# A change to a kernel

A Trainium2 kernel in Tile for eight cores. Each change is traced through the code before it is run; then its result is given, and at the end why.

## The inputs

From the reference program:

~~~python
D_MODEL = 1024
BATCH = 1
SEQ = 256
DEPTH = 2
D_MIX = D_MODEL
LRU_WIDTH = D_MIX // 2
LRU_BLOCKS = 8
LRU_BLOCK_W = LRU_WIDTH // LRU_BLOCKS
LRU_C = 8.0
CONV_WIDTH = 4
CONV_PAD = (CONV_WIDTH // 2, CONV_WIDTH - 1 - CONV_WIDTH // 2)
N_HEADS = 8
N_KV_HEADS = 2
KV_GROUP = N_HEADS // N_KV_HEADS
HEAD_DIM = (D_MIX - LRU_WIDTH) // N_HEADS
ATT_WIDTH = N_HEADS * HEAD_DIM
KV_WIDTH = N_KV_HEADS * HEAD_DIM
WINDOW = 128
BLOCK = 128
N_BUCKETS = 32
MAX_DISTANCE = 128
D_FF = ((8 * D_MODEL // 3 + 255) // 256) * 256
FFN_RES = 0.5
EPS = 1e-6
NEG_INF = -1e30
D_IN = 2 * LRU_WIDTH + ATT_WIDTH + 2 * KV_WIDTH
SPLITS = (LRU_WIDTH, 2 * LRU_WIDTH, 2 * LRU_WIDTH + ATT_WIDTH, 2 * LRU_WIDTH + ATT_WIDTH + KV_WIDTH)
kernel_name = 'hymba_style_rglru_swa_macaron_encoder'
~~~

The reference program's inputs, by name, type and shape, before any split over the cores:

~~~text
x: bfloat16 [1, 256, 1024]
ffn1_norm: bfloat16 [2, 1024]
ffn1_w_gate: bfloat16 [2, 1024, 2816]
ffn1_w_up: bfloat16 [2, 1024, 2816]
ffn1_w_down: bfloat16 [2, 2816, 1024]
mix_norm: bfloat16 [2, 1024]
w_in: bfloat16 [2, 1024, 1792]
conv_w: bfloat16 [2, 4, 512]
conv_b: bfloat16 [2, 512]
lru_w_a: bfloat16 [2, 2, 8, 64, 64]
lru_b_a: bfloat16 [2, 2, 512]
lru_w_x: bfloat16 [2, 2, 8, 64, 64]
lru_b_x: bfloat16 [2, 2, 512]
lru_lambda: bfloat16 [2, 2, 512]
attn_sink: bfloat16 [2, 8]
rel_bias: bfloat16 [32, 8]
lru_out_norm: bfloat16 [2, 512]
attn_out_norm: bfloat16 [2, 512]
w_out: bfloat16 [2, 1024, 1024]
ffn2_norm: bfloat16 [2, 1024]
ffn2_w_gate: bfloat16 [2, 1024, 2816]
ffn2_w_up: bfloat16 [2, 1024, 2816]
ffn2_w_down: bfloat16 [2, 2816, 1024]
final_norm: bfloat16 [1024]
~~~

## The kernel

This version passes the check below.

~~~python
import math
import numpy as np
import ml_dtypes
from concourse import mybir, bass
AF = mybir.ActivationFunctionType
OP = mybir.AluOpType
BF = mybir.dt.bfloat16
F32 = mybir.dt.float32
AXX = mybir.AxisListType.X
ET = mybir.EngineType
CORES = ("core_a", "core_b", "hbm")
EPS = 1e-6
NEG = -1e30
def input_shard_spec():
    last2 = (None, CORES)
    last3 = (None, None, CORES)
    return {
        "ffn1_w_gate": last3, "ffn1_w_up": last3, "ffn1_w_down": last3,
        "ffn2_w_gate": last3, "ffn2_w_up": last3, "ffn2_w_down": last3,
        "w_out": last3,
        "mix_norm": last2, "ffn2_norm": last2, "final_norm": (CORES,),
        "conv_w": last3, "conv_b": last2,
        "lru_w_a": (None, None, CORES, None, None), "lru_w_x": (None, None, CORES, None, None),
        "lru_b_a": last3, "lru_b_x": last3, "lru_lambda": last3,
        "attn_sink": last2, "rel_bias": last2,
    }
def bias_table():
    d = np.arange(512) - 255
    n = np.abs(d)
    nf = np.maximum(n, 1).astype(np.float32)
    large = 8 + (np.log(nf / np.float32(8)) / np.float32(math.log(16)) * np.float32(8)).astype(np.int32)
    large = np.minimum(large, 15)
    bucket = (d > 0).astype(np.int32) * 16 + np.where(n < 8, n, large)
    tab = np.zeros((33, 512), np.float32)
    ok = n <= 128
    tab[bucket[ok], np.arange(512)[ok]] = 1.0
    tab[32, ~ok] = NEG
    return tab.astype(ml_dtypes.bfloat16)
def kernel(tc, ins, outs):
    nc = tc.nc
    out = outs[0]
    GROUPS = [list(range(8))]
    V, S, P, T = nc.vector, nc.scalar, nc.gpsimd, nc.tensor
    tab_dram = nc.inline_tensor(bias_table(), name="bias_tab")
    skew = nc.dram_tensor("skew_scratch", [128, 512], BF)
    pid = nc.sync.partition_id()
    pcol = nc.sync.snap(pid * 64)
    kcol = nc.sync.snap((pid // 4) * 64)
    fcol = nc.sync.snap(pid * 128)
    with tc.sbuf_pool(name="const", bufs=1) as cp, tc.sbuf_pool(name="tmp", bufs=2) as tp, \
            tc.sbuf_pool(name="mix", bufs=1) as mp, \
            tc.psum_pool(name="psg", bufs=4) as pg4, \
            tc.psum_pool(name="psq", bufs=2) as pq2, tc.psum_pool(name="psd", bufs=2) as pd2, \
            tc.manual_schedule(engines={ET.PE, ET.Activation, ET.DVE, ET.Pool, ET.SP}):
        def ps(pool, dt=F32):
            return pool.tile([128, 512] if dt == F32 else [128, 1024], dt, name="ps", tag="ps")
        def ctile(shape, dt, name):
            return cp.tile(shape, dt, name=name)
        xd = {e: [ctile([128, 8, 128], BF, f"xd{e}_{n}") for n in range(2)] for e in (1, 2, 3, 4, 5, 6)}
        sd = {e: [ctile([128, 8, 1], F32, f"sd{e}_{n}") for n in range(2)] for e in (1, 2, 3, 4, 5, 6)}
        hd = {f: [ctile([128 if c < 2 else 96, 8, 128], BF, f"hd{f}_{n}_{c}") for n in range(2) for c in range(3)] for f in range(2)}
        yd = [ctile([128, 8, 256], BF, f"yd{l}") for l in range(2)]
        ysd = [[ctile([128, 8, 2], F32, f"ysd{l}{j}") for j in range(2)] for l in range(2)]
        shared = [t[:] for d in (xd, sd, hd) for v in d.values() for t in v] + [t[:] for t in yd + ysd[0] + ysd[1]]
        def dep(a, b):
            tc.add_manual_dep(a.ins, b.ins.name, mybir.DependencyInfo(mybir.DependencyClass.Sync, mybir.DependencyReason.DATA), reason="load window")
        def load(dst, src, after=None, eng=None):
            d = (eng or nc.sync).dma_start(out=dst, in_=src)
            if after is not None:
                dep(d, after)
        xf = ctile([128, 2, 1024], BF, "xf")
        g0row = ctile([8, 128], BF, "g0row")
        lamr = ctile([2, 128], BF, "lamr")
        rows = ctile([15, 128], BF, "rows")
        goro = ctile([16, 128], BF, "goro")
        brow = ctile([1, 2, 128], BF, "brow")
        mg = ctile([65, 2, 2, 5, 128], BF, "mg")
        frow = ctile([1, 128], BF, "frow")
        srow = ctile([1, 2], BF, "srow")
        rb = ctile([33, 1], BF, "rb")
        tab = ctile([33, 512], BF, "tab")
        wab = ctile([64, 2, 2, 128], BF, "wab")
        xo = ctile([128, 2, 128], BF, "xo")
        xin = ins["x"][0].rearrange("(n p) d -> p n d", p=128)
        V.memset(rows[:], 0.0)
        load(xf[:, 0, :], xin[:, 0, :])
        load(lamr[:].rearrange("l (d c) -> l d c", d=2), ins["lru_lambda"][:, :, :])
        load(g0row[:], ins["ffn1_norm"][0].rearrange("(k p) -> k p", p=128))
        load(xf[:, 1, :], xin[:, 1, :])
        small = [(rows[0:2, :], ins["mix_norm"][:, :]), (rows[2:4, :], ins["ffn2_norm"][:, :]),
                 (goro[:, 0:64], ins["attn_out_norm"].rearrange("l (r c) -> (l r) c", c=64)),
                 (goro[:, 64:128], ins["lru_out_norm"].rearrange("l (r c) -> (l r) c", c=64)),
                 (rows[5:6, 0:64], ins["conv_b"][0:1, :]), (rows[10:11, 0:64], ins["conv_b"][1:2, :]),
                 (rows[6:10, 0:64], ins["conv_w"][0]), (rows[11:15, 0:64], ins["conv_w"][1]),
                 (rb[0:32, :], ins["rel_bias"][:, :])]
        small2 = [(brow[:, :, 0:64], ins["conv_b"].rearrange("(o l) c -> o l c", o=1)),
                  (brow[:, :, 64:128], ins["conv_b"].rearrange("(o l) c -> o l c", o=1)),
                  (mg[64:65, :, 0, 0, :].rearrange("o l (d c) -> o l d c", d=2), ins["lru_b_a"].rearrange("(o l) d c -> o l d c", o=1)),
                  (mg[64:65, :, 1, 0, :].rearrange("o l (d c) -> o l d c", d=2), ins["lru_b_x"].rearrange("(o l) d c -> o l d c", o=1)),
                  (frow[:], ins["final_norm"].rearrange("(o f) -> o f", o=1)),
                  (srow[:], ins["attn_sink"].rearrange("l o -> o l"))]
        wgu, wd0, wd1 = {}, {}, {}
        for f in range(4):
            wgu[f] = ctile([128, 8, 2, 352], BF, f"wgu{f}")
            wd0[f] = ctile([128, 8, 256], BF, f"wd0{f}")
            wd1[f] = ctile([96, 8, 128], BF, f"wd1{f}")
        FN = [("ffn1", 0), ("ffn2", 0), ("ffn1", 1), ("ffn2", 1)]
        def load_gu1(f, k0, k1, j, after=None):
            pre, l = FN[f]
            nm = ("_w_gate", "_w_up")[j]
            load(wgu[f][:, k0:k1, j, :], ins[pre + nm][l].rearrange("(k p) f -> p k f", p=128)[:, k0:k1, :], after)
        def load_gu(f, k0, k1, after=None):
            for j in range(2):
                load_gu1(f, k0, k1, j, after)
        def load_d(f, after=None, parts=(0, 1)):
            pre, l = FN[f]
            d = ins[pre + "_w_down"][l].rearrange("(r i) f -> r i f", r=8)
            for r0 in (0, 4):
                if 0 in parts:
                    load(wd0[f][:, r0:r0 + 4], d[r0:r0 + 4, 0:256, :].rearrange("r (p m) f -> p r (m f)", m=2), after)
            for r0 in (0, 4):
                if 1 in parts:
                    load(wd1[f][:, r0:r0 + 4], d[r0:r0 + 4, 256:352, :].rearrange("r p f -> p r f"), after)
        win = {l: ctile([128, 8, 5, 64], BF, f"win{l}") for l in range(2)}
        wo = {l: ctile([128, 8, 128], BF, f"wo{l}") for l in range(2)}
        def load_win(l, js, after=None):
            w = ins["w_in"][l]
            a = w[:, 0:1536].rearrange("(k p) (j c) -> p k j c", p=128, c=512)
            b = w[:, 1536:1792].rearrange("(k p) (j c) -> p k j c", p=128, c=128)
            for j in js:
                src = a[:, :, j, bass.ds(pcol, 64)] if j < 3 else b[:, :, j - 3, bass.ds(kcol, 64)]
                load(win[l][:, :, j, :], src, after)
        def load_wo(l, after=None):
            o = ins["w_out"][l]
            load(wo[l][64:128], o[0:512, :].rearrange("(r p) f -> p r f", p=64), after)
            load(wo[l][0:64], o[512:1024, :].rearrange("(r p) f -> p r f", p=64), after)
        pre0, l0 = FN[0]
        d0 = ins[pre0 + "_w_down"][l0].rearrange("(r i) f -> r i f", r=8)
        big = [(wd0[0][:, r0:r0 + 4], d0[r0:r0 + 4, 0:256, :].rearrange("r (p m) f -> p r (m f)", m=2)) for r0 in (0, 4)]
        big += [(wd1[0][:, r0:r0 + 4], d0[r0:r0 + 4, 256:352, :].rearrange("r p f -> p r f")) for r0 in (0, 4)]
        load_gu(0, 0, 2)
        load_gu(0, 2, 5)
        load_gu(0, 5, 8)
        for a in big:
            load(*a)
        load(tab[:], tab_dram[:, :])
        load(xo[:], xin[:, :, bass.ds(fcol, 128)])
        load(rows[4:5, :], ins["ffn1_norm"][1:2, bass.ds(fcol, 128)])
        load(wab[:, 0].rearrange("c l (d j) -> c l d j", d=2), ins["lru_w_a"].rearrange("l d o c j -> (o c) l d j"))
        load(wab[:, 1].rearrange("c l (d j) -> c l d j", d=2), ins["lru_w_x"].rearrange("l d o c j -> (o c) l d j"))
        load_win(0, range(3))
        wrm = ctile([128, 512], BF, "wrm")
        V.memset(wrm[:], 0.0)
        ident_f = ctile([128, 128], F32, "ident_f")
        P.memset(ident_f[:], 0.0)
        P.affine_select(out=ident_f[:], in_=ident_f[:], compare_op=OP.not_equal, fill=1.0, base=0,
                        pattern=[[-1, 128]], channel_multiplier=1)
        ident = ctile([128, 128], BF, "ident")
        V.tensor_copy(ident[:], ident_f[:])
        ones_b = ctile([65, 256], BF, "ones_b")
        V.memset(ones_b[:], 1.0)
        one_c = ctile([128, 1], BF, "one_c")
        V.memset(one_c[:], 1.0)
        nhalf = ctile([128, 2], F32, "nhalf")
        V.memset(nhalf[:], -0.5)
        selF = ctile([128, 128], BF, "selF")
        selR = ctile([128, 128], BF, "selR")
        P.memset(selF[:], 0.0)
        P.memset(selR[:], 0.0)
        P.tensor_scalar(out=selF[0:64, 64:128], in0=ident[0:64, 0:64], scalar1=0.5, scalar2=1.0, op0=OP.mult, op1=OP.mult)
        P.tensor_scalar(out=selR[64:128, 64:128], in0=ident[64:128, 64:128], scalar1=0.5, scalar2=1.0, op0=OP.mult, op1=OP.mult)
        P.memset(rb[32:33, :], 1.0)
        xp = ctile([64, 259], BF, "xp")
        P.memset(xp[:], 0.0)
        for a in small + small2[:4]:
            load(*a, eng=nc.gpsimd)
        dact = ctile([1, 2], F32, "dact")
        V.memset(dact[:], 0.5)
        def preload(func):
            S.activation(out=dact[:, 1:2], in_=dact[:, 0:1], func=func)
        preload(AF.Exp)
        def warm(k, pool=None):
            pw = ps(pool or pq2)
            for i in range(k):
                T.matmul(pw[:], lhsT=wrm[:, 0:128], rhs=wrm[:], start=True, stop=True)
        warm(7)
        s_half = ctile([128, 2], F32, "s_half")
        pgt = ps(pd2, BF)
        T.transpose(pgt[:, 8:10], lamr[:], ident[0:2, 0:2])
        T.transpose(pgt[:, 0:8], g0row[:], ident[0:8, 0:8])
        gl0 = ctile([128, 10], F32, "gl0")
        V.tensor_copy(gl0[:], pgt[:, 0:10])
        lam = gl0[:, 8:10]
        al = ctile([128, 2], F32, "al")
        ml = ctile([128, 2], F32, "ml")
        V.tensor_scalar(out=ml[:], in0=lam, scalar1=-1.0, scalar2=0.0, op0=OP.mult, op1=OP.max)
        V.scalar_tensor_tensor(out=al[:], in0=ml[:], scalar=2.0, in1=lam, op0=OP.mult, op1=OP.add)
        el = ctile([128, 2], F32, "el")
        S.activation(out=el[:], in_=al[:], func=AF.Exp, scale=-1.0)
        xT0 = ctile([128, 8, 2, 128], BF, "xT0")
        def xt0(k):
            px = ps(pd2 if k % 2 else pq2, BF)
            for n in range(2):
                T.transpose(px[:, n * 128:(n + 1) * 128], xf[:, n, k * 128:(k + 1) * 128], ident[:])
            src = px[:, 0:256].rearrange("p (n t) -> p n t", n=2)
            if k in (5, 7):
                S.activation(out=xT0[:, k], in_=src, func=AF.Copy, scale=gl0[:, k:k + 1])
            else:
                V.tensor_scalar(out=xT0[:, k], in0=src, scalar1=gl0[:, k:k + 1], scalar2=None, op0=OP.mult)
        rstd = {}
        def make_rstd(e, n, v):
            r = ctile([128, 1], F32, f"rstd{e}_{n}")
            P.tensor_tensor(out=r[:], in0=v[:], in1=nhalf[:, 0:1], op=OP.pow)
            rstd[e, n] = r
        junk, junk2 = (ctile([128, 1024], BF, f"junk{i}") for i in range(2))
        def first_rstd():
            ss = [ctile([128, 1], F32, f"ss0{n}") for n in range(2)]
            S.activation(out=junk[:], in_=xf[:, 0, :], func=AF.Square, accum_out=ss[0][:])
            preload(AF.Silu)
            V.scalar_tensor_tensor(out=junk2[:], in0=xf[:, 1, :], scalar=1.0, in1=xf[:, 1, :], op0=OP.mult, op1=OP.mult, accum_out=ss[1][:])
            for n in range(2):
                v = tp.tile([128, 1], F32, name="v")
                V.tensor_scalar(out=v[:], in0=ss[n][:], scalar1=1.0 / 1024, scalar2=EPS, op0=OP.mult, op1=OP.add)
                make_rstd(0, n, v)
        col = ctile([128, 15], F32, "col")
        hg = ctile([128, 5], F32, "hg")
        gco = ctile([128, 16], BF, "gco")
        epsc = ctile([128, 1], F32, "epsc")
        V.memset(epsc[:], EPS)
        cdiag = ctile([64, 2, 4, 64], BF, "cdiag")
        gfin = ctile([128, 128], F32, "gfin")
        bias = ctile([128, 2, 258], BF, "bias")
        sinkc = ctile([128, 2], F32, "sinkc")
        GI = {1: 0, 2: 2, 3: 4, 4: 1, 5: 3}
        xres, xg = [None, None], [None, None]
        pcs = []
        def cols_mm():
            pc = ps(pd2, BF)
            pcs.append(pc)
            T.transpose(pc[:, 0:15], rows[:], ident[0:15, 0:15])
            T.transpose(pc[:, 272:288], goro[:], ident[0:16, 0:16])
            for n in range(2):
                T.transpose(pc[:, 16 + n * 128:144 + n * 128], xo[:, n, :], ident[:])
        def setup_cols():
            V.scalar_tensor_tensor(out=s_half[:], in0=ml[:], scalar=1.0, in1=el[:], op0=OP.mult, op1=OP.add)
            V.tensor_scalar(out=s_half[:], in0=s_half[:], scalar1=-4.0, scalar2=None, op0=OP.mult)
            pc = pcs[0]
            V.tensor_copy(col[:], pc[:, 0:15])
            V.tensor_scalar(out=hg[:], in0=col[:, 0:5], scalar1=0.5, scalar2=None, op0=OP.mult)
            V.tensor_copy(gco[:], pc[:, 272:288])
            px = pc[:, 16:272]
            for n in range(2):
                xres[n] = tp.tile([128, 128], F32, name=f"xr{n}")
                V.tensor_copy(xres[n][:], px[:, n * 128:(n + 1) * 128])
        def taps(out, mat, c, n, eng):
            w = out.shape[-1]
            eng.tensor_tensor(out=out, in0=mat.unsqueeze(1).to_broadcast([64, n, w]), in1=col[0:64, c:c + n].unsqueeze(2).to_broadcast([64, n, w]), op=OP.mult)
        def setup_conv(l):
            taps(cdiag[:, l], ident[0:64, 0:64], 6 + 5 * l, 4, P)
            taps(mg[0:64, l, 0], wab[:, 0, l, :], 5 + 5 * l, 5, P)
        def setup_conv2(l, eng):
            taps(mg[0:64, l, 1], wab[:, 1, l, :], 5 + 5 * l, 5, eng)
        rbb = ctile([33, 128], BF, "rbb")
        bv = ctile([128, 512], BF, "bv")
        pbs = []
        def bias_row():
            V.tensor_copy(rbb[:], rb[:, 0:1].to_broadcast([33, 128]))
        def bias_mm():
            pb = ps(pd2)
            pbs.append(pb)
            T.matmul(pb[:], lhsT=rbb[:], rhs=tab[:], start=True, stop=True)
        def bias_out(between):
            S.activation(out=bv[:], in_=pbs[0][:], func=AF.Copy)
            load(skew[:, :], bv[:])
            between()
            load(bias[:, :, 0:256], bass.AP(skew[:, :].tensor, 255, [[511, 128], [-128, 2], [1, 256]]))
        def set_sink(l):
            V.tensor_copy(bias[:, :, 256:257], sinkc[:, l:l + 1].to_broadcast([128, 2]).unsqueeze(2))
        def setup_rows():
            pb = ps(pq2)
            T.matmul(pb[:, 0:128], lhsT=ones_b[0:1, 0:128], rhs=frow[:], start=True, stop=True)
            T.matmul(pb[:, 128:130], lhsT=ones_b[0:1, 0:128], rhs=srow[:], start=True, stop=True)
            V.tensor_copy(gfin[:], pb[:, 0:128])
            V.tensor_copy(sinkc[:], pb[:, 128:130])
            set_sink(0)
        with tc.collective(replica_groups=GROUPS, shared_outs=shared, sems=64) as cc:
            used = [0]
            pend, late = [], []
            def flush():
                while pend:
                    pend.pop(0)()
            def bcast(dst, src, pat):
                i = used[0]
                used[0] += 1
                cc.remote_dma_broadcast_einops(dst, src, remote_sem=cc.sems[i], repeat=pat)
                cc.wait_inc(cc.sems[i], 16, acquire=[dst])
            def rr(e, n):
                if e == 0:
                    return
                v = tp.tile([128, 1], F32, name="v")
                jk = tp.tile([128, 8], F32, name="jk")
                V.tensor_scalar(out=jk[:], in0=sd[e][n][:, :, 0], scalar1=1.0 / 1024, scalar2=EPS,
                                op0=OP.mult, op1=OP.add, accum_out=v[:])
                make_rstd(e, n, v)
            pub, hooks = {}, {}
            def set_xg(e, n):
                if e in GI:
                    xg[n] = tp.tile([128, 128], F32, name=f"xg{n}")
                    P.tensor_scalar(out=xg[n][:], in0=xres[n][:], scalar1=col[:, GI[e]:GI[e] + 1], scalar2=1.0, op0=OP.mult, op1=OP.mult)
            def publish(e, n, p, half):
                xs = tp.tile([128, 128], BF, name="xs")
                g = (hg if half else col)[:, GI[e]:GI[e] + 1]
                pub[e, n] = V.scalar_tensor_tensor(out=xs[:], in0=p, scalar=g, in1=xg[n][:], op0=OP.mult, op1=OP.add)
                bcast(xd[e][n][:], xs[:], "R p t -> S p R t")
                xn = tp.tile([128, 128], F32, name=f"xr{n}")
                V.scalar_tensor_tensor(out=xn[:], in0=p, scalar=0.5 if half else 1.0, in1=xres[n][:], op0=OP.mult, op1=OP.add)
                xres[n] = xn
                sq = tp.tile([128, 128], BF, name="sqx")
                S.activation(out=sq[:], in_=xn[:], func=AF.Square)
                def rest():
                    pss = ps(pq2)
                    T.matmul(pss[:, 0:1], lhsT=sq[:], rhs=one_c[:], start=True, stop=True)
                    ssc = tp.tile([128, 1], F32, name="ssc")
                    c = V.tensor_copy(ssc[:], pss[:, 0:1])
                    if (e, n) in hooks:
                        hooks[e, n](c)
                    bcast(sd[e][n][:], ssc[:].rearrange("p (o f) -> p o f", o=1)[:, 0, :], "R p f -> S p R f")
                    set_xg(e + 1, n)
                return rest
            def publish_final(n, p):
                xn = tp.tile([128, 128], F32, name=f"xr{n}")
                V.scalar_tensor_tensor(out=xn[:], in0=p, scalar=0.5, in1=xtok[n][:], op0=OP.mult, op1=OP.add)
                ssc = tp.tile([128, 1], F32, name="ssc")
                jq = tp.tile([128, 128], BF, name="jq")
                S.activation(out=jq[:], in_=xn[:], func=AF.Square, accum_out=ssc[:])
                xs = tp.tile([128, 128], BF, name="xs")
                V.tensor_tensor(out=xs[:], in0=xn[:], in1=gfin[:], op=OP.mult)
                bcast(sd[6][n][:], ssc[:].rearrange("p (o f) -> p o f", o=1)[:, 0, :], "R p f -> S p R f")
                bcast(xd[6][n][:], xs[:], "R p t -> S p R t")
            xtok = {}
            def make_xtok():
                for n in range(2):
                    pt = ps(pq2)
                    T.transpose(pt[:, 0:128], xres[n][:], ident_f[:])
                    xtok[n] = ctile([128, 128], F32, f"xtok{n}")
                    S.activation(out=xtok[n][:], in_=pt[:, 0:128], func=AF.Copy)
            def xT(e, n, k):
                return xT0[:, k, n, :] if e == 0 else xd[e][n][:, k, :]
            def ffn(f, e, early=None, last=None):
                w = wgu[f]
                tokmaj = f == 3
                pm, hh = {}, {}
                WD = (128, 128, 96)
                def reg(n, c):
                    if e > 0:
                        return pm[n, c][:, 0:2 * WD[c]]
                    p = pm[n, c % 2]
                    return p[:, 0:256] if c < 2 else p[:, 256:448]
                def mm(n, c, k):
                    rhs = w[:, k, :, 256:352] if c == 2 else w[:, k, :, c:256:2]
                    T.matmul(reg(n, c), lhsT=xT(e, n, k), rhs=rhs, start=(k == 0 and e > 0), stop=(k == 7), skip_group_check=(e == 0))
                def ev(n, c):
                    r = rstd[e, n][:]
                    W = WD[c]
                    s = tp.tile([128, W], BF, name=f"s{c}")
                    hh[n, c] = tp.tile([128, W], BF, name=f"h{c}")
                    p = reg(n, c)
                    S.activation(out=s[:], in_=p[:, 0:W], func=AF.Silu, scale=r)
                    V.scalar_tensor_tensor(out=hh[n, c][:], in0=p[:, W:2 * W], scalar=r, in1=s[:], op0=OP.mult, op1=OP.mult)
                def tr(n, c):
                    W = 128 if c < 2 else 96
                    q = ps(pq2, BF)
                    T.transpose(q[0:W, 0:128], hh[n, c][:], ident[:])
                    hs = tp.tile([W, 128], BF, name=f"hs{c}")
                    i = V.tensor_copy(hs[:], q[0:W, 0:128])
                    bcast(hd[f % 2][n * 3 + c][:], hs[:], "R p t -> S p R t")
                    return i
                pdn = {}
                def dn(n, c, r0=0, r1=8):
                    for R in range(r0, r1):
                        a, b = hd[f % 2][n * 3 + c][:, R, :], wd1[f][:, R, :] if c == 2 else wd0[f][:, R, c * 128:(c + 1) * 128]
                        if not tokmaj:
                            a, b = b, a
                        T.matmul(pdn[n][:, 0:128], lhsT=a, rhs=b, start=(c == 0 and R == 0), stop=(c == 2 and R == 7))
                def fin(n):
                    if tokmaj:
                        publish_final(n, pdn[n][:, 0:128])
                        return None
                    return publish(e + 1, n, pdn[n][:, 0:128], True)
                rr(e, 0)
                for n in range(2):
                    for b in range(3 if e > 0 else 2):
                        pm[n, b] = ps(pd2 if b == 2 else pg4)
                if e == 0:
                    for b in pm.values():
                        T.matmul(b[:], lhsT=wrm[:, 0:128], rhs=wrm[:], start=True, stop=False, skip_group_check=True)
                    for k in range(8):
                        xt0(k)
                    S.activation(out=el[:], in_=el[:], func=AF.Ln, bias=1.0)
                    first_rstd()
                    for a in small2[4:]:
                        load(*a, eng=nc.gpsimd)
                    bias_row()
                    for n, ks_ in ((0, (0, 1)), (1, (0, 1)), (0, (2, 3, 4)), (1, (2, 3)), (0, (5, 6, 7))):
                        for k in ks_:
                            for c in range(3):
                                mm(n, c, k)
                    for c in range(3):
                        ev(0, c)
                    for k in (4, 5, 6, 7):
                        for c in range(3):
                            mm(1, c, k)
                        if k > 4:
                            tr(0, k - 5)
                    ev(1, 0)
                    warm(2)
                    ev(1, 1)
                    tr(1, 0)
                    ev(1, 2)
                    bias_mm()
                    t11 = tr(1, 1)
                    bias_out(lambda: load_win(0, (3,), t11))
                    cols_mm()
                    tr(1, 2)
                    setup_cols()
                    pdn[0], pdn[1] = ps(pd2), ps(pg4)
                    dn(0, 0)
                    setup_rows()
                    for n in range(2):
                        set_xg(1, n)
                    setup_conv(0)
                    dn(0, 1)
                    dn(0, 2)
                else:
                    for c in range(3):
                        for k in range(8):
                            mm(0, c, k)
                            if k == 7 and c == 0:
                                flush()
                            if k == 4 and c == 2:
                                tr(0, 0)
                        ev(0, c)
                        if c == 1:
                            rr(e, 1)
                            if f == 1:
                                while late:
                                    late.pop()()
                    for c in range(3):
                        for k in range(8):
                            mm(1, c, k)
                            if c == 0 and k in (1, 5):
                                tr(0, 1 + k // 5)
                            if c == 2 and k == 1:
                                tr(1, 0)
                        ev(1, c)
                    pdn[0], pdn[1] = ps(pg4), ps(pg4)
                    dn(0, 0, 0, 3)
                    tr(1, 1)
                    dn(0, 0, 3, 8)
                    dn(0, 1, 0, 5)
                    tr(1, 2)
                    dn(0, 1, 5, 8)
                    dn(0, 2)
                if tokmaj:
                    make_xtok()
                if f in (0, 2):
                    preload(AF.Exp)
                r = fin(0)
                if early:
                    early()
                dn(1, 0)
                dn(1, 1)
                if r:
                    r()
                dn(1, 2)
                r = fin(1)
                if last:
                    last()
                if r:
                    pend.append(r)
                if e == 0:
                    pend.append(lambda: setup_conv2(0, V))
                    late.append(lambda: (setup_conv(1), setup_conv2(1, P)))
            def mixer(l, e, at_y, after_y, after_x):
                w = win[l]
                gs = slice(64, 128)
                t12, prt, t3 = [ps(pg4), ps(pg4)], ps(pg4), ps(pg4)
                pr = prt[:, 0:256]
                pcv, pax, pxx = ps(pd2), ps(pd2), t3
                G = mp.tile([128, 256], F32, name="G")
                g2 = mp.tile([128, 256], F32, name="g2")
                gt = mp.tile([128, 256], F32, name="gt")
                GC = math.sqrt(2.0 / math.pi)
                qs = mp.tile([64, 256], BF, name="qs")
                ks = mp.tile([64, 256], BF, name="ks")
                vs = mp.tile([128, 2, 64], BF, name="vs")
                pl = []
                def conv(n, p=None, j=None):
                    p = pcv if p is None else p
                    lo, hi = ((0, 126), (126, 256))[n]
                    for i in range(4):
                        mv = xp[:, lo + i:hi + i]
                        f, r = (cdiag[:, l, i, :], cdiag[:, l, i, :]) if j is None else (mg[0:64, l, j, i + 1, 0:64], mg[0:64, l, j, i + 1, 64:128])
                        T.matmul(p[0:64, lo:hi], lhsT=f, rhs=mv, start=False, stop=(i == 3), skip_group_check=True)
                        T.matmul(p[64:128, 256 - hi:256 - lo], lhsT=r, rhs=mv[:, ::-1], start=False, stop=(i == 3), skip_group_check=True)
                def gate_bias(j):
                    p = (pax, pxx)[j]
                    T.matmul(p[:, 0:256], lhsT=mg[:, l, j, 0, :], rhs=ones_b[:], start=True, stop=False, skip_group_check=True)
                T.matmul(pcv[:, 0:256], lhsT=brow[:, l, :], rhs=ones_b[0:1, :], start=True, stop=False, skip_group_check=True)
                rr(e, 0)
                for n in range(2):
                    h = slice(n * 128, (n + 1) * 128)
                    for k in range(8):
                        T.matmul(t12[n][:, 0:128], lhsT=w[:, k, 0:2, :], rhs=xT(e, n, k), start=(k == 0), stop=(k == 7))
                    for k in range(8):
                        if n == 0 and k == 5:
                            flush()
                        T.matmul(t12[n][:, 128:256], lhsT=w[:, k, 2:4, :], rhs=xT(e, n, k), start=(k == 0), stop=(k == 7))
                    T.matmul(pr[:, h], lhsT=rstd[e, n][:, 0:1].to_broadcast([128, 128]), rhs=ident_f[:], start=True, stop=True)
                    R = mp.tile([128, 128], F32, name=f"prs{n}")
                    S.activation(out=R[:], in_=pr[:, h], func=AF.Copy)
                    if n:
                        for j, p in ((0, pax), (1, pxx)):
                            gate_bias(j)
                            conv(0, p, j)
                    else:
                        rr(e, 1)
                    cc_ = t12[n]
                    q = cc_[:, 128:256]
                    V.tensor_tensor(out=xp[:, 2 + n * 128:130 + n * 128], in0=cc_[0:64, 0:128], in1=R[0:64], op=OP.mult)
                    V.scalar_tensor_tensor(out=qs[:, h], in0=q[0:64], scalar=0.125, in1=R[0:64], op0=OP.mult, op1=OP.mult)
                    V.tensor_tensor(out=ks[:, h], in0=q[64:128], in1=R[64:128], op=OP.mult)
                    V.tensor_tensor(out=G[gs, h], in0=cc_[gs, 0:128], in1=R[gs], op=OP.mult)
                    P.tensor_tensor(out=g2[gs, h], in0=G[gs, h], in1=G[gs, h], op=OP.mult)
                    P.tensor_scalar(out=g2[gs, h], in0=g2[gs, h], scalar1=0.044715, scalar2=1.0, op0=OP.mult, op1=OP.add)
                    P.tensor_tensor(out=g2[gs, h], in0=g2[gs, h], in1=G[gs, h], op=OP.mult)
                S.activation(out=gt[gs, 0:128], in_=g2[gs, 0:128], func=AF.Tanh, scale=GC)
                conv(1, pax, 0)
                conv(1, pxx, 1)
                for m in range(2):
                    p = ps(pq2)
                    T.matmul(p[:, 0:257], lhsT=ident[:], rhs=bias[:, m, 0:257], start=True, stop=False, skip_group_check=True)
                    T.matmul(p[:, 0:256], lhsT=qs[:, m * 128:(m + 1) * 128], rhs=ks[:], start=False, stop=True, skip_group_check=True)
                    pl.append(p)
                conv(0)
                conv(1)
                t3 = ps(pg4)
                for n in range(2):
                    for k in range(8):
                        T.matmul(t3[:, n * 64:(n + 1) * 64], lhsT=xT(e, n, k), rhs=w[:, k, 4, :], start=(k == 0), stop=(k == 7))
                warm(4, pg4)
                ng, pe, rs = {}, {}, {}
                def neg(n):
                    ng[n] = mp.tile([128, 1], F32, name=f"ng{n}")
                    V.tensor_reduce(out=ng[n][:], in_=pl[n][:, 0:257], axis=AXX, op=OP.max, negate=True)
                for n in range(2):
                    pe[n] = mp.tile([128, 258], BF, name=f"pe{n}")
                    rs[n] = mp.tile([128, 1], F32, name=f"rs{n}")
                def softexp(n):
                    S.activation(out=pe[n][:, 0:257], in_=pl[n][:, 0:257], func=AF.Exp, bias=ng[n][:], accum_out=rs[n][:])
                Tr = mp.tile([128, 256], F32, name="Tr")
                S.activation(out=Tr[:], in_=pax[:, 0:256], func=AF.Tanh, scale=0.5)
                L = mp.tile([128, 256], F32, name="L")
                V.tensor_scalar(out=L[:], in0=Tr[:], scalar1=1.0, scalar2=s_half[:, l:l + 1], op0=OP.add, op1=OP.mult)
                Ti = mp.tile([128, 256], F32, name="Ti")
                S.activation(out=Ti[:], in_=pxx[:, 0:256], func=AF.Tanh, scale=0.5)
                neg(0)
                neg(1)
                av = mp.tile([128, 256], F32, name="av")
                S.activation(out=av[:], in_=L[:], func=AF.Exp)
                th = mp.tile([128, 256], F32, name="th")
                S.activation(out=th[:], in_=L[:], func=AF.Tanh, scale=-1.0)
                softexp(0)
                S.activation(out=gt[gs, 128:256], in_=g2[gs, 128:256], func=AF.Tanh, scale=GC)
                softexp(1)
                a2 = mp.tile([128, 256], F32, name="a2")
                V.tensor_tensor(out=a2[:], in0=av[:], in1=av[:], op=OP.mult)
                m = mp.tile([128, 256], F32, name="m")
                V.scalar_tensor_tensor(out=m[:], in0=a2[:], scalar=1.0, in1=th[:], op0=OP.add, op1=OP.mult)
                wv = mp.tile([128, 256], F32, name="wv")
                V.scalar_tensor_tensor(out=wv[:], in0=Ti[:], scalar=1.0, in1=pcv[:, 0:256], op0=OP.add, op1=OP.mult)
                gl = mp.tile([128, 256], F32, name="gl")
                V.scalar_tensor_tensor(out=gl[gs], in0=gt[gs], scalar=1.0, in1=G[gs], op0=OP.add, op1=OP.mult)
                P.tensor_tensor(out=wo[l][:], in0=wo[l][:], in1=gco[:, l * 8:l * 8 + 8].unsqueeze(2).to_broadcast([128, 8, 128]), op=OP.mult)
                sq = mp.tile([128, 256], F32, name="sq")
                S.activation(out=sq[:], in_=m[:], func=AF.Sqrt, scale=0.25)
                ptp = ps(pg4, BF)
                for n in range(2):
                    V.reciprocal(rs[n][:], rs[n][:])
                    pn = mp.tile([128, 256], BF, name=f"pn{n}")
                    V.tensor_scalar(out=pn[:], in0=pe[n][:, 0:256], scalar1=rs[n][:], scalar2=None, op0=OP.mult)
                    for kt in range(2):
                        T.transpose(ptp[:, kt * 256 + n * 128:kt * 256 + n * 128 + 128], pn[:, kt * 128:(kt + 1) * 128], ident[:])
                for n in range(2):
                    V.tensor_scalar(out=vs[:, n, :], in0=t3[:, n * 64:(n + 1) * 64], scalar1=rstd[e, n][:], scalar2=None, op0=OP.mult)
                pT = mp.tile([128, 2, 256], BF, name="pT")
                S.activation(out=pT[:].rearrange("p k t -> p (k t)"), in_=ptp[:, 0:512], func=AF.Copy)
                pat = ps(pg4)
                for kt in range(2):
                    T.matmul(pat[0:64, 0:256], lhsT=vs[:, kt, :], rhs=pT[:, kt, :], start=(kt == 0), stop=(kt == 1))
                uv = mp.tile([128, 256], F32, name="uv")
                V.tensor_tensor(out=uv[:], in0=wv[:], in1=sq[:], op=OP.mult)
                hsc = mp.tile([128, 256], BF, name="hsc")
                V.tensor_tensor_scan(hsc[:], av[:], uv[:], 0.0, OP.mult, OP.add)
                yb = mp.tile([128, 256], BF, name="yb")
                sqy = mp.tile([128, 256], BF, name="sqy")
                yrs = {}
                def ysum(j):
                    hp = slice(j * 64, j * 64 + 64)
                    pys = ps(pq2)
                    for n in range(2):
                        T.matmul(pys[:, n:n + 1], lhsT=sqy[hp, n * 128:(n + 1) * 128], rhs=one_c[hp, :], start=True, stop=True)
                    y = mp.tile([128, 2], F32, name=f"yss{j}")
                    c = V.tensor_copy(y[:], pys[:, 0:2])
                    bcast(ysd[l][j][:], y[:], "R p f -> S p R f")
                    return c
                def yrstd(j):
                    yv = mp.tile([128, 2], F32, name=f"yv{j}")
                    V.tensor_reduce(out=yv[:], in_=ysd[l][j][:].rearrange("p r f -> p f r"), axis=AXX, op=OP.add)
                    yq = mp.tile([128, 2], F32, name=f"yq{j}")
                    S.activation(out=yq[:], in_=yv[:], func=AF.Sqrt, scale=1.0 / 512, bias=epsc[:])
                    yrs[j] = mp.tile([128, 2], F32, name=f"yrs{j}")
                    V.reciprocal(yrs[j][:], yq[:])
                S.activation(out=yb[0:64], in_=pat[0:64, 0:256], func=AF.Copy)
                bcast(yd[l][0:64], yb[0:64], "R p t -> S p R t")
                S.activation(out=sqy[0:64], in_=pat[0:64, 0:256], func=AF.Square)
                ph = ps(pd2)
                T.matmul(ph[:, 0:256], lhsT=selF[:], rhs=hsc[:], start=True, stop=False)
                T.matmul(ph[:, 0:256], lhsT=selR[:], rhs=hsc[:][:, ::-1], start=False, stop=True)
                lasty = V.tensor_tensor(out=yb[gs], in0=ph[gs, 0:256], in1=gl[gs], op=OP.mult)
                bcast(yd[l][64:128], yb[gs], "R p t -> S p R t")
                at_y(lasty)
                ysum(0)
                S.activation(out=sqy[gs], in_=yb[gs], func=AF.Square)
                yrstd(0)
                pa, pb = ps(pg4), ps(pg4)
                def om(p, n, j):
                    hp = slice(j * 64, j * 64 + 64)
                    for R in range(8):
                        T.matmul(p[:, n * 128:(n + 1) * 128], lhsT=yd[l][hp, R, n * 128:(n + 1) * 128], rhs=wo[l][hp, R, :], start=(R == 0), stop=(R == 7))
                warm(1)
                om(pa, 0, 0)
                after_y(ysum(1))
                om(pa, 1, 0)
                x1 = {}
                for n in range(2):
                    x1[n] = mp.tile([128, 128], F32, name=f"x1{n}")
                    V.tensor_scalar(out=x1[n][:], in0=pa[:, n * 128:(n + 1) * 128], scalar1=yrs[0][:, n:n + 1], scalar2=None, op0=OP.mult)
                yrstd(1)
                preload(AF.Silu)
                om(pb, 0, 1)
                om(pb, 1, 1)
                rest, pts = [], []
                warm(1)
                for n in range(2):
                    tt = mp.tile([128, 128], F32, name=f"tt{n}")
                    V.scalar_tensor_tensor(out=tt[:], in0=pb[:, n * 128:(n + 1) * 128], scalar=yrs[1][:, n:n + 1], in1=x1[n][:], op0=OP.mult, op1=OP.add)
                    pts.append(ps(pd2))
                    T.transpose(pts[n][:, 0:128], tt[:], ident_f[:])
                for n in range(2):
                    rest.append(publish(e + 1, n, pts[n][:, 0:128], False))
                warm(3)
                after_x()
                for r in rest:
                    r()
            def w_m0(c):
                load_wo(0, c)
                load_gu(1, 0, 4, c)
                load_gu(1, 4, 8, c)
                load_d(1, c)
                load_win(1, (0,), c)
            def w_m1(c):
                load_wo(1, c)
                load_gu(3, 0, 4, c)
                load_gu(3, 4, 8, c)
                load_d(3, c, (0,))
            hooks[1, 1] = w_m0
            hooks[4, 1] = w_m1
            ffn(0, 0, last=lambda: load_win(0, (4,), pub[1, 1]))
            mixer(0, 1, lambda c: load_win(1, (1,), c), lambda c: (load_gu1(2, 0, 4, 0, c), load_win(1, (2,), c)), lambda: [load_gu1(2, *a, pub[2, 1]) for a in ((0, 4, 1), (4, 8, 0), (4, 8, 1))])
            set_sink(1)
            ffn(1, 2, early=lambda: load_win(1, (3,), pub[3, 0]), last=lambda: load_d(2, pub[3, 1]))
            ffn(2, 3, early=lambda: load_win(1, (4,), pub[4, 0]))
            mixer(1, 4, lambda c: load_d(3, c, (1,)), lambda c: None, lambda: None)
            ffn(3, 5)
            for n in range(2):
                rr(6, n)
            for n in range(2):
                for j in range(2):
                    o = (junk, junk2)[n][:, j * 512:(j + 1) * 512]
                    V.tensor_scalar(out=o, in0=xd[6][n][:, 4 * j:4 * j + 4].rearrange("p r f -> p (r f)"), scalar1=rstd[6, n][:], scalar2=None, op0=OP.mult)
                    (nc.sync, nc.scalar)[j].dma_start(out=out[0, n * 128:(n + 1) * 128, j * 512:(j + 1) * 512], in_=o)
~~~

## The check

Each version is built for the chip and then run in the instruction-level simulator with its race detector on. The run must end, and the outputs must be finite and agree with the reference within bounds. A version can fail by a data race, a semaphore race, a deadlock, NaN or inf, wrong values, a read of memory that it has not written, or a refusal by the build. The simulator fills memory that was never written with NaN and refuses most reads of bytes that still belong to an earlier tile. Tile gives a tile its slot at its first write; tiles of one tag take their slots in the order in which the code first writes them, while other ready work may be reordered; a deadlock over slots is found when the kernel is built.

## Change 1, to the kernel above

~~~diff
--- before.py
+++ after.py
@@ -60,8 +60,8 @@
         sd = {e: [ctile([128, 8, 1], F32, f"sd{e}_{n}") for n in range(2)] for e in (1, 2, 3, 4, 5, 6)}
         hd = {f: [ctile([128 if c < 2 else 96, 8, 128], BF, f"hd{f}_{n}_{c}") for n in range(2) for c in range(3)] for f in range(2)}
         yd = [ctile([128, 8, 256], BF, f"yd{l}") for l in range(2)]
-        ysd = [[ctile([128, 8, 2], F32, f"ysd{l}{j}") for j in range(2)] for l in range(2)]
-        shared = [t[:] for d in (xd, sd, hd) for v in d.values() for t in v] + [t[:] for t in yd + ysd[0] + ysd[1]]
+        ysd = [ctile([128, 8, 4], F32, f"ysd{l}") for l in range(2)]
+        shared = [t[:] for d in (xd, sd, hd) for v in d.values() for t in v] + [t[:] for t in yd + ysd]
         def dep(a, b):
             tc.add_manual_dep(a.ins, b.ins.name, mybir.DependencyInfo(mybir.DependencyClass.Sync, mybir.DependencyReason.DATA), reason="load window")
         def load(dst, src, after=None, eng=None):
@@ -112,15 +112,14 @@
         def load_gu(f, k0, k1, after=None):
             for j in range(2):
                 load_gu1(f, k0, k1, j, after)
-        def load_d(f, after=None, parts=(0, 1)):
+        def load_d1(f, i, after=None):
             pre, l = FN[f]
             d = ins[pre + "_w_down"][l].rearrange("(r i) f -> r i f", r=8)
-            for r0 in (0, 4):
-                if 0 in parts:
-                    load(wd0[f][:, r0:r0 + 4], d[r0:r0 + 4, 0:256, :].rearrange("r (p m) f -> p r (m f)", m=2), after)
-            for r0 in (0, 4):
-                if 1 in parts:
-                    load(wd1[f][:, r0:r0 + 4], d[r0:r0 + 4, 256:352, :].rearrange("r p f -> p r f"), after)
+            r0 = i % 2 * 4
+            if i < 2:
+                load(wd0[f][:, r0:r0 + 4], d[r0:r0 + 4, 0:256, :].rearrange("r (p m) f -> p r (m f)", m=2), after)
+            else:
+                load(wd1[f][:, r0:r0 + 4], d[r0:r0 + 4, 256:352, :].rearrange("r p f -> p r f"), after)
         win = {l: ctile([128, 8, 5, 64], BF, f"win{l}") for l in range(2)}
         wo = {l: ctile([128, 8, 128], BF, f"wo{l}") for l in range(2)}
         def load_win(l, js, after=None):
@@ -134,15 +133,11 @@
             o = ins["w_out"][l]
             load(wo[l][64:128], o[0:512, :].rearrange("(r p) f -> p r f", p=64), after)
             load(wo[l][0:64], o[512:1024, :].rearrange("(r p) f -> p r f", p=64), after)
-        pre0, l0 = FN[0]
-        d0 = ins[pre0 + "_w_down"][l0].rearrange("(r i) f -> r i f", r=8)
-        big = [(wd0[0][:, r0:r0 + 4], d0[r0:r0 + 4, 0:256, :].rearrange("r (p m) f -> p r (m f)", m=2)) for r0 in (0, 4)]
-        big += [(wd1[0][:, r0:r0 + 4], d0[r0:r0 + 4, 256:352, :].rearrange("r p f -> p r f")) for r0 in (0, 4)]
         load_gu(0, 0, 2)
         load_gu(0, 2, 5)
         load_gu(0, 5, 8)
-        for a in big:
-            load(*a)
+        for i in range(4):
+            load_d1(0, i)
         load(tab[:], tab_dram[:, :])
         load(xo[:], xin[:, :, bass.ds(fcol, 128)])
         load(rows[4:5, :], ins["ffn1_norm"][1:2, bass.ds(fcol, 128)])
@@ -346,7 +341,7 @@
                     S.activation(out=xtok[n][:], in_=pt[:, 0:128], func=AF.Copy)
             def xT(e, n, k):
                 return xT0[:, k, n, :] if e == 0 else xd[e][n][:, k, :]
-            def ffn(f, e, early=None, last=None):
+            def ffn(f, e, early=None, last=None, gap=None):
                 w = wgu[f]
                 tokmaj = f == 3
                 pm, hh = {}, {}
@@ -449,7 +444,9 @@
                         for k in range(8):
                             mm(1, c, k)
                             if c == 0 and k in (1, 5):
-                                tr(0, 1 + k // 5)
+                                i = tr(0, 1 + k // 5)
+                                if gap and k == 5:
+                                    gap(i)
                             if c == 2 and k == 1:
                                 tr(1, 0)
                         ev(1, c)
@@ -481,7 +478,7 @@
                 if e == 0:
                     pend.append(lambda: setup_conv2(0, V))
                     late.append(lambda: (setup_conv(1), setup_conv2(1, P)))
-            def mixer(l, e, at_y, after_y, after_x):
+            def mixer(l, e, after_y):
                 w = win[l]
                 gs = slice(64, 128)
                 t12, prt, t3 = [ps(pg4), ps(pg4)], ps(pg4), ps(pg4)
@@ -591,6 +588,7 @@
                     V.tensor_scalar(out=pn[:], in0=pe[n][:, 0:256], scalar1=rs[n][:], scalar2=None, op0=OP.mult)
                     for kt in range(2):
                         T.transpose(ptp[:, kt * 256 + n * 128:kt * 256 + n * 128 + 128], pn[:, kt * 128:(kt + 1) * 128], ident[:])
+                warm(2, pg4)
                 for n in range(2):
                     V.tensor_scalar(out=vs[:, n, :], in0=t3[:, n * 64:(n + 1) * 64], scalar1=rstd[e, n][:], scalar2=None, op0=OP.mult)
                 pT = mp.tile([128, 2, 256], BF, name="pT")
@@ -604,23 +602,11 @@
                 V.tensor_tensor_scan(hsc[:], av[:], uv[:], 0.0, OP.mult, OP.add)
                 yb = mp.tile([128, 256], BF, name="yb")
                 sqy = mp.tile([128, 256], BF, name="sqy")
-                yrs = {}
+                pys = ps(pq2)
                 def ysum(j):
                     hp = slice(j * 64, j * 64 + 64)
-                    pys = ps(pq2)
                     for n in range(2):
-                        T.matmul(pys[:, n:n + 1], lhsT=sqy[hp, n * 128:(n + 1) * 128], rhs=one_c[hp, :], start=True, stop=True)
-                    y = mp.tile([128, 2], F32, name=f"yss{j}")
-                    c = V.tensor_copy(y[:], pys[:, 0:2])
-                    bcast(ysd[l][j][:], y[:], "R p f -> S p R f")
-                    return c
-                def yrstd(j):
-                    yv = mp.tile([128, 2], F32, name=f"yv{j}")
-                    V.tensor_reduce(out=yv[:], in_=ysd[l][j][:].rearrange("p r f -> p f r"), axis=AXX, op=OP.add)
-                    yq = mp.tile([128, 2], F32, name=f"yq{j}")
-                    S.activation(out=yq[:], in_=yv[:], func=AF.Sqrt, scale=1.0 / 512, bias=epsc[:])
-                    yrs[j] = mp.tile([128, 2], F32, name=f"yrs{j}")
-                    V.reciprocal(yrs[j][:], yq[:])
+                        T.matmul(pys[:, 2 * j + n:2 * j + n + 1], lhsT=sqy[hp, n * 128:(n + 1) * 128], rhs=one_c[hp, :], start=True, stop=True)
                 S.activation(out=yb[0:64], in_=pat[0:64, 0:256], func=AF.Copy)
                 bcast(yd[l][0:64], yb[0:64], "R p t -> S p R t")
                 S.activation(out=sqy[0:64], in_=pat[0:64, 0:256], func=AF.Square)
@@ -629,10 +615,20 @@
                 T.matmul(ph[:, 0:256], lhsT=selR[:], rhs=hsc[:][:, ::-1], start=False, stop=True)
                 lasty = V.tensor_tensor(out=yb[gs], in0=ph[gs, 0:256], in1=gl[gs], op=OP.mult)
                 bcast(yd[l][64:128], yb[gs], "R p t -> S p R t")
-                at_y(lasty)
+                S.activation(out=sqy[gs], in_=yb[gs], func=AF.Square)
                 ysum(0)
-                S.activation(out=sqy[gs], in_=yb[gs], func=AF.Square)
-                yrstd(0)
+                ysum(1)
+                yss = mp.tile([128, 4], F32, name="yss")
+                c = V.tensor_copy(yss[:], pys[:, 0:4])
+                bcast(ysd[l][:], yss[:], "R p f -> S p R f")
+                after_y(c)
+                yv = mp.tile([128, 4], F32, name="yv")
+                V.tensor_reduce(out=yv[:], in_=ysd[l][:].rearrange("p r f -> p f r"), axis=AXX, op=OP.add)
+                yq = mp.tile([128, 4], F32, name="yq")
+                S.activation(out=yq[:], in_=yv[:], func=AF.Sqrt, scale=1.0 / 512, bias=epsc[:])
+                preload(AF.Silu)
+                yrs = mp.tile([128, 4], F32, name="yrs")
+                V.reciprocal(yrs[:], yq[:])
                 pa, pb = ps(pg4), ps(pg4)
                 def om(p, n, j):
                     hp = slice(j * 64, j * 64 + 64)
@@ -640,48 +636,48 @@
                         T.matmul(p[:, n * 128:(n + 1) * 128], lhsT=yd[l][hp, R, n * 128:(n + 1) * 128], rhs=wo[l][hp, R, :], start=(R == 0), stop=(R == 7))
                 warm(1)
                 om(pa, 0, 0)
-                after_y(ysum(1))
                 om(pa, 1, 0)
                 x1 = {}
                 for n in range(2):
                     x1[n] = mp.tile([128, 128], F32, name=f"x1{n}")
-                    V.tensor_scalar(out=x1[n][:], in0=pa[:, n * 128:(n + 1) * 128], scalar1=yrs[0][:, n:n + 1], scalar2=None, op0=OP.mult)
-                yrstd(1)
-                preload(AF.Silu)
+                    V.tensor_scalar(out=x1[n][:], in0=pa[:, n * 128:(n + 1) * 128], scalar1=yrs[:, n:n + 1], scalar2=None, op0=OP.mult)
                 om(pb, 0, 1)
                 om(pb, 1, 1)
                 rest, pts = [], []
                 warm(1)
                 for n in range(2):
                     tt = mp.tile([128, 128], F32, name=f"tt{n}")
-                    V.scalar_tensor_tensor(out=tt[:], in0=pb[:, n * 128:(n + 1) * 128], scalar=yrs[1][:, n:n + 1], in1=x1[n][:], op0=OP.mult, op1=OP.add)
+                    V.scalar_tensor_tensor(out=tt[:], in0=pb[:, n * 128:(n + 1) * 128], scalar=yrs[:, 2 + n:3 + n], in1=x1[n][:], op0=OP.mult, op1=OP.add)
                     pts.append(ps(pd2))
                     T.transpose(pts[n][:, 0:128], tt[:], ident_f[:])
                 for n in range(2):
                     rest.append(publish(e + 1, n, pts[n][:, 0:128], False))
                 warm(3)
-                after_x()
                 for r in rest:
                     r()
             def w_m0(c):
                 load_wo(0, c)
                 load_gu(1, 0, 4, c)
                 load_gu(1, 4, 8, c)
-                load_d(1, c)
+                for i in range(4):
+                    load_d1(1, i, c)
                 load_win(1, (0,), c)
             def w_m1(c):
                 load_wo(1, c)
                 load_gu(3, 0, 4, c)
                 load_gu(3, 4, 8, c)
-                load_d(3, c, (0,))
+                for i in range(2):
+                    load_d1(3, i, c)
             hooks[1, 1] = w_m0
+            hooks[2, 1] = lambda c: [load_gu1(2, *a, c) for a in ((0, 4, 1), (4, 8, 0), (4, 8, 1))]
+            hooks[3, 1] = lambda c: load_d1(2, 2, c)
             hooks[4, 1] = w_m1
             ffn(0, 0, last=lambda: load_win(0, (4,), pub[1, 1]))
-            mixer(0, 1, lambda c: load_win(1, (1,), c), lambda c: (load_gu1(2, 0, 4, 0, c), load_win(1, (2,), c)), lambda: [load_gu1(2, *a, pub[2, 1]) for a in ((0, 4, 1), (4, 8, 0), (4, 8, 1))])
+            mixer(0, 1, lambda c: (load_win(1, (1, 2), c), load_gu1(2, 0, 4, 0, c)))
             set_sink(1)
-            ffn(1, 2, early=lambda: load_win(1, (3,), pub[3, 0]), last=lambda: load_d(2, pub[3, 1]))
-            ffn(2, 3, early=lambda: load_win(1, (4,), pub[4, 0]))
-            mixer(1, 4, lambda c: load_d(3, c, (1,)), lambda c: None, lambda: None)
+            ffn(1, 2, early=lambda: load_win(1, (3,), pub[3, 0]), last=lambda: load_d1(2, 1, pub[3, 1]), gap=lambda c: load_d1(2, 0, c))
+            ffn(2, 3, early=lambda: load_win(1, (4,), pub[4, 0]), gap=lambda c: load_d1(2, 3, c))
+            mixer(1, 4, lambda c: [load_d1(3, i, c) for i in (2, 3)])
             ffn(3, 5)
             for n in range(2):
                 rr(6, n)
~~~

### Trace

1. The diff, in order.
 - `ysd`: two `[128, 8, 2]` tiles per layer become one `[128, 8, 4]`; `shared` follows.
 - `load_d` becomes `load_d1(f, i, after)`, with i of 0..3; the `big` list becomes four `load_d1(0, i)` calls.
 - `ffn` gains `gap`, called after `tr(0, 2)` in the n=1 loop.
 - `mixer` loses `at_y` and `after_x`, and `after_y` moves.
 - `warm(2, pg4)` comes after the `ptp` transposes.
 - `pys` becomes one `pq2` tile used by both `ysum(0)` and `ysum(1)` at columns `2*j+n`; one copy, one broadcast, one reduce, Sqrt and reciprocal on four columns follow.
 - The Square of `sqy[gs]` moves above `ysum(0)`; `preload(AF.Silu)` moves up.
 - `x1` and `tt` index `yrs[:, n:n+1]` and `yrs[:, 2+n:3+n]`.
 - Hooks and call sites for weight loads are rearranged.

2. Is every down-weight piece still loaded before its reader? `load_d1` with i=0,1 gives r0=0,4 of `wd0`; i=2,3 gives r0=0,4 of `wd1`.
 - f=0: all four at the start.
 - f=1: all four in `w_m0`, called by `hooks[1, 1]`, whose `rest` sits in `pend` and is flushed in mixer 0 at n=0, k=5.
 - f=2: i=0 from `gap` of `ffn(1, 2)`, i=1 from its `last`, i=2 from `hooks[3, 1]` (flushed in `ffn(2, 3)` at c=0, k=7), i=3 from that call's `gap`. All precede `dn(0, 0, 0, 3)` of f=2.
 - f=3: i=0,1 in `w_m1`, i=2,3 in `after_y` of mixer 1.
 Each is written under its own name before `dn` reads it.

3. The other loads: `win[1]` gets j=0 from `w_m0`, 1 and 2 from `after_y`, 3 and 4 from the `early` callbacks. `wgu[2]` gets (0,4,0) from `after_y`, and (0,4,1), (4,8,0), (4,8,1) from `hooks[2, 1]`, which runs in `for r in rest: r()` with n=1. That is before `ffn(2, 3)`. Complete.

4. Could a load on the in-order SP queue wait on something that itself waits for a later load? The anchors are `c` (the copy of `pss` or `pys`), `i` (the `hs` copy) and `pub[...]`. Take `load_d1(2, 3, c)` in the gap of `ffn(2, 3)`: its anchor needs `hh[0, 2]`, hence `wgu[2]` and `rstd`, whose loads were issued earlier. For `after_y` in mixer 1, the anchor needs `sqy`, hence `win[1]`, all issued earlier. No anchor needs a later load, so no cycle closes here.

5. Semaphores: `bcast` takes `cc.sems[used]`, a fresh index on each call. Two broadcasts of `ysd` per mixer become one, so the total falls by two and no index is reused. The reduce follows `wait_inc(..., acquire=[dst])` with `dst = ysd[l][:]`. The source view is `[128, 4]`, and the destination `[128, 8, 4]` matches `"R p f -> S p R f"`. Closed by the single fresh index.

6. Indices: `ysum(j)` writes columns 2j and 2j+1. The reduce yields f=0..3 per partition. `yrs[:, n]` is the attention half for `pa` (j=0), and `yrs[:, 2+n]` the recurrence half for `pb` (j=1). These agree with `om(pa, n, 0)` and `om(pb, n, 1)`. Numerically, each half is scaled by 1/512 as before.

7. `pg4` slots with `warm(2, pg4)`: the first writes run `t12[0]`, `t12[1]`, `prt`, first `t3` (`pxx`), new `t3`, warm, `ptp`, new warm, `pat`, `pa`, `pb`. The slot of `pxx` is free for the new warm by then: its last reader is the `Ti` activation, earlier on ACT. The new `t3` slot is last read by the `vs` instructions, and `pat` needs `vs` anyway. The first warm has no reader, and `ptp` is read by the `pT` copy. No wait is circular.

8. `pq2` slots: `pl[0]`, `pl[1]`, `pys`, warm. `pys` is first written after `softexp(0)`, which releases `pl[0]`; the copy into `yss` releases it. The `warm(1)` after it takes the slot of `pl[1]`. Fine.

9. Now the four matmuls into one `pys` bank. `ysum(0)` uses `lhsT=sqy[0:64, ...]` and `one_c[0:64]`: contraction rows 0-63, row tile at 0. `ysum(1)` uses `sqy[64:128, ...]` and `one_c[64:128]`: row tile at 64. Both write all 128 partitions, columns 0,1 and 2,3, of the same bank. Does `start=True` of the second pair harm the first? The PSUM page of the Trainium skill says that first-matmul clearing touches bits and not data, and nothing accumulates here, so values survive.

10. But is the pair ordered? The same page warns that different row tiles may not access one PSUM bank at once, that software must synchronise them, and that two TensorE writes from different row tiles of one tiling mode into one bank × quadrant raise the collision error, or give silently wrong sums at one or two columns. These matmuls are one column wide. Tile gives two TensorE instructions queue order only, which is declared enough except across row tiles. So the question is whether a wait happens to cover it.

11. `ysum(1)` n=0 waits for the Square of `sqy[gs]` on ACT. That Square waits for `lasty` on DVE, which waits for the `selR` matmul into `ph`. `selR` precedes `ysum(0)` on PE. No instruction in that chain reads `pys` or waits for `ysum(0)`: the Square is now written before `ysum(0)` and touches partitions 64-127 only. The `yss` copy, the first reader of `pys`, comes after all four matmuls. So no edge runs from completion of `ysum(0)` to start of `ysum(1)`.

12. Does timing separate them anyway? `ysum(0)` needs the Square of `sqy[0:64]`, which precedes the `sqy[gs]` Square on ACT. In practice `ysum(0)` can start one ACT instruction earlier, so a real overlap is unlikely, provided PE is not held up. That is duration and not order; a detector of unordered accesses would not credit it.

13. Does any unchanged line already mix disjoint row tiles in a bank? `brow` (K=1) and `cdiag` (K=64) in `pcv` both begin at row 0. `mg` (K=65) and the conv taps (K=64) in `pax` both begin at row 0 and share rows. `om` keeps j=0 in `pa` and j=1 in `pb`. The removed `pys = ps(pq2)` inside `ysum` likewise gave each j its own tile. The merged `pys` is the only bank with tiles at rows 0 and 64.

14. Remaining operands: the Sqrt and reciprocal on `[128, 4]` fp32 in SBUF are legal. `preload(AF.Silu)` after the Sqrt is followed only by ACT instructions that do not rely on the Sqrt table; it writes `dact` alone. `yss` is written by `V.tensor_copy` before the broadcast reads it.

15. Weighing: loads, slots, indices, semaphores and tables close. What stays open is `pys`, written from row tiles 0 and 64 with nothing between `ysum(0)` and `ysum(1)`. It is met first in mixer 0. The forecast is a reported PSUM bank conflict between those matmuls; the remaining chance of a pass rests on the ACT delay of step 12 being accepted as separation.

Verdict before the run: it fails with a data race (chance of passing: 35 in 100).

### Result

The version failed with a data race.

~~~text
concourse.bass_interp.WorkerRaceCondition: Worker process crashed during simulation: 1 (exit code 1), 2 (exit code 1), 3 (exit code 1), 4 (exit code 1), 5 (exit code 1), 6 (exit code 1), 7 (exit code 1), 8 (exit code 1)
Worker 1 raised bass_rust.PsumBankConflict: PSUM bank conflict (core 0): PE WRITE(ps_794) and the earlier PE WRITE(ps_794) both use PSUM bank 5, partitions 0-31, and nothing orders them: the earlier instruction is PE instruction #524 and engine PE is only synchronized with PE instructions through #520. PSUM collision: two Tensor Engine matmuls from different row tiles (stationary operands at SBUF partitions 0 and 64, tiling mode 64x128) write the same PSUM bank quadrant (partitions 0-127 and 0-127) without ordering. The PE array runs different row tiles of one tiling mode concurrently; on trn2 [cut]
Prior Instruction I-807 :  PE Matmult out=[dt.float32@ps_794_set+1:[[512, 128], [1, 1]]] in=[dt.bfloat16@one_c_219_set:[[1, 64], [1, 1]], dt.bfloat16@sqy_793_set+128:[[256, 64], [1, 128]]] start_tensor_calc=True stop_tensor_calc=True tile_size=(64, 128) tile_position=(0, 0) ldweights=False  layer=timed_kernel
Current Instruction I-808 :  PE Matmult out=[dt.float32@ps_794_set+2:[[512, 128], [1, 1]]] in=[dt.bfloat16@one_c_219_set+64:[[1, 64], [1, 1]], dt.bfloat16@sqy_793_set+16384:[[256, 64], [1, 128]]] start_tensor_calc=True stop_tensor_calc=True tile_size=(64, 128) tile_position=(64, 0) ldweights=False  layer=timed_kernel
Prior Instruction Traceback:
File "kernel.py", line 676, in kernel
mixer(0, 1, lambda c: (load_win(1, (1, 2), c), load_gu1(2, 0, 4, 0, c)))
File "kernel.py", line 619, in mixer
ysum(0)
File "kernel.py", line 609, in ysum
T.matmul(pys[:, 2 * j + n:2 * j + n + 1], lhsT=sqy[hp, n * 128:(n + 1) * 128], rhs=one_c[hp, :], start=True, stop=True)
E
~~~

## Trying a fix

Steps 10 and 11 found it: I-807 is `ysum(0)` at n=1, row tile 0; I-808 is `ysum(1)` at n=0, row tile 64. Both write `ps_794` in bank 5; PE #524 is uncovered, since synchronisation reaches only #520. Each j needs its own PSUM tile.

~~~diff
--- before.py
+++ after.py
@@ -603,9 +603,9 @@
                 yb = mp.tile([128, 256], BF, name="yb")
                 sqy = mp.tile([128, 256], BF, name="sqy")
-                pys = ps(pq2)
+                pys = [ps(pq2), ps(pq2)]
                 def ysum(j):
                     hp = slice(j * 64, j * 64 + 64)
                     for n in range(2):
-                        T.matmul(pys[:, 2 * j + n:2 * j + n + 1], lhsT=sqy[hp, n * 128:(n + 1) * 128], rhs=one_c[hp, :], start=True, stop=True)
+                        T.matmul(pys[j][:, n:n + 1], lhsT=sqy[hp, n * 128:(n + 1) * 128], rhs=one_c[hp, :], start=True, stop=True)
                 S.activation(out=yb[0:64], in_=pat[0:64, 0:256], func=AF.Copy)
                 bcast(yd[l][0:64], yb[0:64], "R p t -> S p R t")
@@ -620,5 +620,6 @@
                 ysum(1)
                 yss = mp.tile([128, 4], F32, name="yss")
-                c = V.tensor_copy(yss[:], pys[:, 0:4])
+                for j in range(2):
+                    c = V.tensor_copy(yss[:, 2 * j:2 * j + 2], pys[j][:, 0:2])
                 bcast(ysd[l][:], yss[:], "R p f -> S p R f")
                 after_y(c)
~~~

The two row tiles now write separate banks, while two copies still fill one `yss` for the single broadcast. In `pq2` the tiles replace `pl[0]` and `pl[1]`, released by `softexp(0)` and `softexp(1)`; the next `warm(1)` waits for the first copy, which follows its matmuls, so no cycle forms. Both uses of a slot are separated by readers. The main remaining risk is a fault in the moved loads that the early stop in mixer 0 hid. Chance of passing: 88 in 100.

The patched version passed the check.

The pass confirms that separate tiles remove the bank conflict and that no second fault stood behind it in the simulator; the patched version was not run on a chip. The patch cures the fault and gives up the shared `pys` tile and its single copy; one `yss` and one broadcast stay. "Each j needs its own PSUM tile" is too strong: a wait ordering the two row tiles' writes would also serve.

## Why change 1 failed

The deciding rule is on the PSUM page of the Trainium skill and in the message: different row tiles must not access one bank at once, and software must order them; Tile gives two TensorE instructions queue order only. Before the change, `pys = ps(pq2)` inside `ysum` gave each j its own tile, whose copy came before any reuse of its slot. A chip is exposed too, by that page's measurements; whether this pair overlaps in time there is not run.

The trace in hindsight. The forecast was right. Steps 9 to 11 decided it. Step 7 is false in "the first writes run `t12[0]`, `t12[1]`, `prt`, first `t3` (`pxx`)": `pr[:, h]`, a view of `prt`, is written in the n=0 pass, before `t12[1]` is written in the n=1 pass, so the order is `t12[0]`, `prt`, `t12[1]`, `pxx`. `pxx` is still the fourth. Step 12's "a real overlap is unlikely" was a guess about timing that the result leaves open; it settles only that the detector gives such delay no credit. The patched version keeps the load, hook and `pg4` changes of steps 2 to 7, which shows in the simulator that they hold.

To carry over. When a change merges PSUM tiles of matmuls whose stationary operands start at different partitions, check whether the row tiles differ in one tiling mode and whether a wait or an explicit drain orders the writes to the shared bank quadrant; disjoint columns and queue order are then not enough.
